# A change to a kernel

A Trainium2 kernel in raw Bass. Each change is traced through the code before it is run; then its result is given, and at the end why.

## The inputs

From the reference program:

~~~python
D_MODEL = 1024
BATCH = 1
SEQ = 1024
DEPTH = 1
N_BRANCHES = 4
BRANCH_WIDTH = D_MODEL // 4
RMS_EPS = 1e-6
CONV_WIDTH = 4
GLA_HEADS = 4
GLA_DV = BRANCH_WIDTH // GLA_HEADS
GLA_DK = GLA_DV // 2
GLA_RANK = 16
GLA_GATE_NORM = 16.0
GLA_CHUNK = 64
GLA_QK_W = GLA_HEADS * GLA_DK
GLA_V_W = GLA_HEADS * GLA_DV
LRU_WIDTH = BRANCH_WIDTH
LRU_BLOCKS = 4
LRU_C = 8.0
DIFF_HEADS = 4
DIFF_DV = BRANCH_WIDTH // DIFF_HEADS
DIFF_DH = DIFF_DV // 2
DIFF_QK_W = DIFF_HEADS * 2 * DIFF_DH
DIFF_V_W = DIFF_HEADS * DIFF_DV
Q_BLOCK = 128
GDN_HEADS = 4
GDN_DK = BRANCH_WIDTH // GDN_HEADS
GDN_DV = BRANCH_WIDTH // GDN_HEADS
GDN_CHUNK = 64
GDN_QK_W = GDN_HEADS * GDN_DK
GDN_V_W = GDN_HEADS * GDN_DV
IN_SPLITS = (GLA_QK_W, GLA_QK_W, GLA_V_W, GLA_V_W, 2 * GLA_RANK,
             LRU_WIDTH, LRU_WIDTH,
             DIFF_QK_W, DIFF_QK_W, DIFF_V_W,
             2 * GDN_QK_W + GDN_V_W, GDN_V_W, 4 * GDN_HEADS)
D_IN = sum(IN_SPLITS)
MEM_LEN = 256
XATTN_HEADS = 4
TOP_K = 2
~~~

The reference program's inputs, by name, type and shape:

~~~text
x: float32 [1, 1024, 1024]
mem: float32 [1, 256, 1024]
mix_norm: float32 [1, 1024]
w_in: float32 [1, 1024, 3120]
gla_lr_up: float32 [1, 2, 16, 128]
gla_lr_bias: float32 [1, 2, 128]
gla_norm: float32 [1, 64]
lru_conv_w: float32 [1, 4, 256]
lru_conv_b: float32 [1, 256]
lru_w_a: float32 [1, 2, 4, 64, 64]
lru_b_a: float32 [1, 2, 256]
lru_w_x: float32 [1, 2, 4, 64, 64]
lru_b_x: float32 [1, 2, 256]
lru_lambda: float32 [1, 2, 256]
diff_lq1: float32 [1, 32]
diff_lk1: float32 [1, 32]
diff_lq2: float32 [1, 32]
diff_lk2: float32 [1, 32]
diff_norm: float32 [1, 64]
gdn_conv_w: float32 [1, 4, 768]
gdn_a_log: float32 [1, 2, 4]
gdn_dt_bias: float32 [1, 2, 4]
gdn_norm: float32 [1, 64]
merge_w: float32 [1, 4, 1024, 1024]
merge_b: float32 [1, 4, 1024]
branch_up: float32 [1, 4, 256, 1024]
mix_out: float32 [1, 1024, 1024]
xattn_norm: float32 [1, 1024]
mem_norm: float32 [1, 1024]
xattn_wq: float32 [1, 1024, 1024]
xattn_wkv: float32 [1, 1024, 2048]
xattn_wo: float32 [1, 1024, 1024]
moe_norm: float32 [1, 1024]
moe_w_group: float32 [1, 1024, 4]
moe_b_group: float32 [1, 4]
moe_w_expert: float32 [1, 1024, 32]
moe_b_expert: float32 [1, 32]
moe_w1: float32 [1, 32, 1024, 512]
moe_w3: float32 [1, 32, 1024, 512]
moe_w2: float32 [1, 32, 512, 1024]
final_norm: float32 [1024]
~~~

## The kernel

This version passes the check below. Parts that the changes do not touch are left out, as marked.

~~~python
import math
from contextlib import ExitStack
import concourse.bass as bass
from concourse import mybir
P = 128
T = 1024
D = 1024
KT = D // P
TT = T // P
NH = 4
WS = 256.0
GSCALE = 1 / 16
# ... lines 13 to 18 left out
NE = 32
# ... lines 20 to 23 left out
NOV = (2 * T - 1) // P
# ... lines 25 to 29 left out
U32 = mybir.dt.uint32
# ... lines 31 to 57 left out
        self.sem, self.name, self.n, self.known, self.found = sem, name, 0, known, {}
    def mark(self, *key):
        self.n += 1
        assert key not in self.found, (self.name, key)
        self.found[key] = self.n
        return self.sem, 1
    def at(self, *key):
        if self.known is None:
            return self.sem, 1
        return self.sem, self.known[self.name][key]
    def last(self):
        return self.sem, self.n
def plan_panels(A):
# ... lines 71 to 79 left out
    def tm(name):
# ... lines 81 to 132 left out
def plan_schedule(panels):
    order = []
    at = [0]
    index = {p["name"]: i for i, p in enumerate(panels)}
# ... lines 137 to 161 left out
        for step in between:
# ... lines 163 to 197 left out
    gdn = [("fin", "diff")] + [None] * 8 + [("gdn_scal",)] + [None] * 2 + [("fin_tr", "diff")] + [None] * 2 + [("gdn_gam",)] + [None] * 2 + [("gdn_rows",)] + [None] * 2
    gdn += [("gdn_conv", "nq")] + [None] * 8 + [("gdn_silu", "nq")] + [None] * 3 + [("gdn_ss", "nq")] + [None] * 5
    gdn += [("gdn_conv", "nk"), ("gdn_norm", "nq")] + [None] * 8 + [("gdn_silu", "nk")] + [None] * 3 + [("gdn_ss", "nk")] + [None] * 5
    gdn += [("gdn_norm", "nk"), ("gdn_conv", "nv"), None, ("gdn_tm", "nk")] + [None] * 7
    gdn += [("gdn_silu", "nv"), ("gdn_first",)] + [None] * 2 + [("gdn_tm", "nv"), None]
# ... lines 203 to 218 stand in the diff
    again = [x for tt in range(TT) for x in (None, ("x_again", tt))]
    dense(*merge(3), between=[("fin", "gdn"), ("fin_gate", "gdn")] + [None] * 11 + [("early_in",), ("fin_tr", "gdn"), ("mem_again",)]
# ... lines 221 to 225 left out
    for tt in range(TT):
        late += [("norm_tile", "x1", tt)] + [None] * 3
    late += [None] * (64 + 32 + 18 - late.count(None))
    last = 2 * NH - 1
# ... lines 230 to 242 left out
def build(nc, A, out, known):
# ... lines 244 to 254 left out
    with ExitStack() as ctx:
        def sem(name):
            return ctx.enter_context(nc.semaphore(name))
        def counter(name):
            if name not in counters:
                counters[name] = Counter(sem(name), name, known)
            return counters[name]
        SB = ctx.enter_context(nc.sbuf_tensor("arena", [P, 52992], F32))
        PS = ctx.enter_context(nc.psum_tensor("psum", [P, 8, 512], F32))
        def f32(off, *shape):
            n = 1
            for s in shape:
                n *= s
            v = SB[:, off:off + n]
            if len(shape) == 2:
                v = v.rearrange("p (a b) -> p a b", b=shape[1])
            if len(shape) == 3:
                v = v.rearrange("p (a b c) -> p a b c", b=shape[1], c=shape[2])
            return v
# ... lines 274 to 283 left out
        at = [0]
# ... lines 285 to 304 left out
        BR = take(0)
# ... lines 306 to 335 left out
        LXP = SB[:, o:o + 2056].rearrange("p (a b) -> p a b", b=1028)
        LU = f32(o + 2056, 2, T)
        LG_ = f32(o + 4104, 2, T)
# ... lines 339 to 341 left out
        GQK = f32(BR, 2, T)
# ... lines 343 to 357 left out
        DQT = (f16(BR, 2, T), f16(BR + 1024, 2, T))
        DKT = (f16(BR + 2048, 2, T), f16(BR + 3072, 2, T))
# ... lines 360 to 380 left out
        UN = BR + 11776
        LQ_OFF = (UN, YP_OFF + 2048)
        LQ = [f32(o, 2048) for o in LQ_OFF]
        NLT = [[f32(o + 1024 * d, NH, P) for d in range(2)] for o in LQ_OFF]
# ... lines 385 to 391 stand in the diff
        XZC = [f32(BR + 10752 + 512 * s, 16, 32) for s in range(2)]
        INV_OFF = (BR + 8192, BR + 2048)
        NU = [f32(o, 32, 32) for o in INV_OFF]
        NUT = [f32(o + 1024, 32, 32) for o in INV_OFF]
        RAW = [SB[:, o:o + 2056].rearrange("p (a b) -> p a b", b=1028) for o in (UN, BR + 8184)]
        RAW_OF = {"nq": RAW[0], "nk": RAW[1], "nv": RAW[0]}
        NVF = f32(UN + 2056, 2, T)
        NSQ = f32(UN + 4104, 2, T)
        NZT = f32(BR + 2048, TT, 256)
        NTMP = f32(UN + 2048, TT, 256)
        assert UN + 7680 <= 52992, UN
# ... lines 403 to 412 left out
        GAS = n_gas.rearrange("p (d c h) -> p d c h", d=2, c=TT)
        GROWS = n_tmp.rearrange("p (k n) -> p k n", k=2)[0:64]
        BES = n_bes.rearrange("p (d c h) -> p d c h", d=2, c=TT)
# ... lines 416 to 442 left out
        SLOT = f32(o + 480, 2, TT)
        SLOTU = f32(o + 496, 2 * TT).bitcast(U32)
        IDX = f32(o + 512, NBLK).bitcast(U32)
# ... lines 446 to 452 stand in the diff
        XT2 = [tuple(f16(BR + 16384 + 1024 * s + 512 * q, KT, P) for q in range(2)) for s in range(2)]
        XN = [f32(H_OFF + 16384 + 1024 * tt, D) for tt in range(TT)]
# ... lines 455 to 468 left out
        r_gm, r_gs, r_m1, r_m2, r_x, r_ex, r_wm = (f32(o + 224 + 8 * j, TT) for j in range(7))
# ... lines 470 to 482 left out
        def bc(ap, *shape):
            return ap.broadcast_to(list(shape))
# ... lines 485 to 520 left out
        stack_in = [sem(f"diff_stack_in{h}") for h in range(NH)]
# ... lines 522 to 544 left out
        gates = [n for n, k in enumerate(kind_of) if k[0] == "gate" and n not in kept]
# ... lines 546 to 554 left out
        early = [n for n in gates if kind_of[n][1] == 3 and kind_of[n][2] in EARLY]
        def early_gate(kind):
            return f32(BR + 4096 * kind[3] + 512 * kind[2], 512)
        gate_out = [sem(f"early_gate_out{s}") for s in range(2)]
        gate_in = sem("early_gates_in")
        par_in = sem("params_in")
        N_PAR = 4
        x_in = [sem(f"x_in{tt}") for tt in range(TT)]
        x_again = sem("x_again")
        mem_in = sem("mem_in")
        gain_in = sem("gain_in")
        GAINS = ["x", "mem", "x1", "x2"]
# ... lines 567 to 573 stand in the diff
        inv_out = [sem(f"gdn_inv_out{b}") for b in range(2)]
        xhat_out = [sem(f"xhat_out{tt}") for tt in range(TT)]
        wr_in = sem("router_w_in")
        LAST_MM = len(kind_of) - 1
        w_in = [[sem(f"w{n}_in{half}") for half in range(2)] for n in (1, 3, 2)]
        w_hi = [sem(f"w{n}_hi") for n in (1, 3, 2)]
        w_lo = [sem(f"w{n}_lo") for n in (1, 3, 2)]
        rows_in = [sem(f"rows_in{s}") for s in range(2)]
        y_out = [sem(f"y_out{s}") for s in range(2)]
        pe_xt, pe_a1, pe_a3, pe_gt, pe_y = (sem(f"expert_pe_{n}") for n in ("xt", "a1", "a3", "gt", "y"))
        pe_used = (pe_a1, pe_a3, pe_y)
        act_sl, act_xt, act_gt, act_y = (sem(f"expert_act_{n}") for n in ("silu", "xt", "gt", "y"))
        vec_g, vec_xt, vec_gt = (sem(f"expert_vec_{n}") for n in ("g", "xt", "gt"))
        y_in = [sem(f"y_in{tt}") for tt in range(TT)]
        out_done = sem("out_done")
        spare_rows = sem("spare_rows")
        low_again = sem("low_rows_again")
        low_in = [sem(f"low_rows_in{tt}") for tt in range(TT)]
        def after(eng, semaphore, value):
            if not (isinstance(value, int) and value <= 0):
                eng.wait_ge(semaphore, value)
# ... lines 595 to 619 left out
        def make_lo(e, m, half):
            nc.vector.wait_ge(w_hi[m], 2 * e + half + 1)
            hi, lo = pieces(e, m)
            nc.vector.scalar_tensor_tensor(half_of(lo, half), half_of(XLAND[m], half), WS, half_of(hi, half),
                                           ALU.mult, ALU.subtract).then_inc(w_lo[m], 1)
        def beyond(eng, body):
            number = eng.value_load(OVI[0:1, 16:17], min_val=0, max_val=NOV)
# ... lines 627 to 633 stand in the diff
                what = step[0]
                if what == "mm":
# ... lines 636 to 652 left out
                    of = len(items) if kind[0] == "up" else len(items) // 4
# ... lines 654 to 767 left out
                elif what == "diff_qk":
                    u = step[1]
                    h, qt = divmod(u, TT)
# ... lines 771 to 794 left out
                elif what == "diff_pv":
                    u = step[1]
                    h, qt = divmod(u, TT)
# ... lines 798 to 1071 left out
            def block_beyond(e, j):
# ... lines 1073 to 1080 left out
        def _(sp):
            for step in schedule:
# ... lines 1083 to 1101 left out
                elif step[0] == "diff_stack":
# ... lines 1103 to 1109 left out
                    for m in range(2):
                        rows_of = slice(64 * (h % 2) + 32 * m, 64 * (h % 2) + 32 * m + 32)
                        for j in range(4):
                            to = slice(32 * j, 32 * j + 32)
                            sp.dma_start(KSTACK[h % 2][to, m, :], DKT[j % 2][rows_of, h // 2, :]).then_inc(stack_in[h], 16)
                            sp.dma_start(QSTACK[h % 2][to, m, :], DQT[j // 2][rows_of, h // 2, :]).then_inc(stack_in[h], 16)
                elif step[0] == "early_in":
                    sp.wait_ge(*counter("vec_fin").at("done", "gdn"))
# ... lines 1118 to 1121 left out
                elif step[0] == "x_again":
                    tt = step[1]
                    if tt == 0:
                        sp.wait_ge(*counter("pe_fin").at("tr", "gdn", 1))
# ... lines 1126 to 1145 left out
            sp.dma_start(gain_row, A["gains"][4].partition_broadcast(P)).then_inc(gain_in, 16)
            def load(e, m, done):
                for half in range(2):
                    sp.wait_ge(w_lo[m], 2 * done - 1 + half)
                    sp.dma_start(half_of(XLAND[m], half).unsqueeze(1), WSRC[m][:, bass.ds(e, 1), half * (KT, KT, KE)[m] // 2:(half + 1) * (KT, KT, KE)[m] // 2])\
                        .then_inc(w_in[m][half], 16)
            def ahead(e, s, n):
                for m in range(2):
                    if not (isinstance(e, int) and e >= NE - 2):
                        load(e + 2, m, e + 2)
# ... lines 1156 to 1168 stand in the diff
                sp.dma_start(out[tt * P:tt * P + P, :], XH_OUT[tt]).then_inc(out_done, 16)
            sp.wait_ge(out_done, 16 * TT)
        landed, n_land = {}, [0] * NLAND
        for i, p in enumerate(panels):
# ... lines 1173 to 1177 left out
        def _(act):
            S = nc.scalar
            for step in schedule:
# ... lines 1181 to 1190 left out
                elif what == "evac":
# ... lines 1192 to 1199 left out
                    if n in kept:
                        if n == kept[0]:
                            act.wait_ge(*counter("vec_gdn").at("state", TT - 1, 1))
                        S.activation(early_gate(kind), bank, ACT.Tanh, scale=0.5 / WS,
                                     bias=half_b[:, 8 * kind[1] + kind[2]:8 * kind[1] + kind[2] + 1]).then_inc(*e.mark(n))
                    elif name == "gate":
# ... lines 1206 to 1208 left out
                        elif gate_no[n] >= 2:
                            act.wait_ge(*counter("vec_evac").at(up_of(gates[gate_no[n] - 2])))
# ... lines 1211 to 1243 left out
                    elif name != "up":
# ... lines 1245 to 1251 left out
                        elif name in ("lx", "nq", "nk", "nv"):
                            base = LXP if name == "lx" else RAW_OF[name]
                            dst, src = base[:, kind[1], 2 + kind[2] * 512:2 + kind[2] * 512 + 512], bank
                        else:
                            base = {"lg": LG_, "gqk": GQK, "dq": DQT[0], "dk": DKT[0]}[name]
# ... lines 1257 to 1478 left out
                elif what == "diff_pv":
                    u = step[1]
                    h, qt = divmod(u, TT)
# ... lines 1482 to 1497 left out
                elif what == "gdn_ss":
                    s = step[1]
                    a, v, q = counter("act_gdnp"), counter("vec_gdnp"), counter("pe_gdn")
                    if s != "nv":
# ... lines 1502 to 1508 left out
                        S.activation(NSQ, NSQ, ACT.Exp, scale=-0.5, bias=lneighth if s == "nq" else 0.0).then_inc(*a.mark("rn", s))
                elif what == "gdn_tm":
                    s = step[1]
                    a, v, q = counter("act_gdnp"), counter("vec_gdnp"), counter("pe_gdn")
                    if s != "nq":
                        for j in range(4):
                            act.wait_ge(*q.at("tm", s, j))
                            S.activation((NKT if s == "nk" else NVT)[:, 2 * j:2 * j + 2, :],
                                         PS[:, 2 + j, :].rearrange("p (c n) -> p c n", c=2), ACT.Copy).then_inc(*a.mark("tm", s, j))
                elif what == "gdn_scal":
# ... lines 1519 to 1524 left out
                    S.activation(n_t[1], n_t[1], ACT.Exp).then_inc(*a.mark("e"))
                    S.activation(n_al, rows[:, R_ALOG:R_ALOG + 8], ACT.Exp).then_inc(*a.mark("al"))
                elif what == "gdn_gam":
                    a, v = counter("act_gdnp"), counter("vec_gdnp")
                    act.wait_ge(*counter("pe_gdn").at("gam"))
                    S.activation(n_eg, PS[:, 6, 0:192], ACT.Exp).then_inc(*a.mark("eg"))
                elif what == "gdn_rows":
                    a = counter("act_gdnp")
                    act.wait_ge(*counter("pe_gdn").at("rows"))
                    S.activation(GROWS[:, 0, :], PS[0:64, 6, 256:384], ACT.Copy).then_inc(*a.mark("rows"))
                    S.activation(GROWS[:, 1, :], PS[0:64, 6, 256:384], ACT.Exp).then_inc(*a.mark("egrows"))
                    act.wait_ge(*a.at("egrows"))
                    S.dma_start(A["gdn_rows"].rearrange("k r n -> r k n"), GROWS).then_inc(rows_out, 16)
                elif what == "gdn_first":
# ... lines 1539 to 1564 stand in the diff
                            for b in range(4):
                                bp = slice(32 * b, 32 * b + 32)
                                u0 = 16 * d + 4 * ((i ^ d) % 4)
                                S.activation(GDIAG[i // 4][bp, u0:u0 + 4, :], NLT[i % 2][d][bp, :, bp], ACT.Copy)\
                                    .then_inc(*a.mark("diag", i, d, b))
                elif what == "gdn_c":
                    i, part = step[1:]
                    a, v, q = (counter(f"{e}_gdn") for e in ("act", "vec", "pe"))
                    for d in range(2):
                        c = i if d == 0 else TT - 1 - i
                        if part == 0:
# ... lines 1576 to 1579 left out
                            for u in range(2):
                                r0 = 32 * d + 4 * c + 2 * u
                                S.dma_start(NQD[d][64 * u:64 * u + 64], A["gdn_rows"][1, r0:r0 + 2].partition_broadcast(64)).then_inc(eg_in, 16)
                        elif part in (2, 3):
                            rows_y, cols_y = OFF[d]
                            if part == 2:
                                act.wait_ge(*q.at("y", i, d, 6))
                                S.activation(NY[d][rows_y, :, cols_y], PS[rows_y, 2 + 3 * d, :].rearrange("p (h n) -> p h n", h=NH)[:, :, cols_y],
                                             ACT.Copy, scale=-1.0).then_inc(*a.mark("yn", i, d, 6))
                            else:
                                act.wait_ge(*q.at("zy", i, d, 6))
                                S.activation(NZ_[d][cols_y, :, rows_y], PS[cols_y, 4 + 3 * d, :].rearrange("p (h n) -> p h n", h=NH)[:, :, rows_y],
# ... lines 1592 to 1597 left out
                            act.wait_ge(*q.at("o", i, d))
                            S.activation(NO[:, c, :], PS[:, 2 + 3 * d, 0:256], ACT.Copy).then_inc(*a.mark("o", i, d))
# ... lines 1600 to 1605 stand in the diff
                    b = step[1]
                    act.wait_ge(*counter("act_gdn").at("diag", 4 * b + 3, 1, 3))
                    S.dma_start(A["gdn_diag"][b].rearrange("u (p c) -> p u c", c=32), GDIAG[b]).then_inc(diag_out[b], 16)
                elif what == "gdn_read":
# ... lines 1610 to 1614 left out
                    else:
                        act.wait_ge(*counter("act_gdn").at("dt", 1, 1))
                    for d, m in enumerate((NUT[b], NU[b])):
                        S.dma_start(m[64 * d:64 * d + 64].rearrange("p r c -> p (r c)"),
# ... lines 1619 to 1625 stand in the diff
                                        m[64 * d:64 * d + 64].rearrange("p r c -> p (r c)")).then_inc(inv_out[b], 16)
                elif what == "gdn_load":
# ... lines 1628 to 1631 left out
                    if i < 2:
                        act.wait_ge(*counter("act_gdn").at("diag", TT - 2 + i, 1, 3))
# ... lines 1634 to 1636 left out
                elif what == "gdn_load_inv":
# ... lines 1638 to 1643 left out
                    for n in range(2):
                        S.dma_start(XZC[s][:, 8 * n:8 * n + 8, :],
                                    A["gdn_inv"][b, n, 8 * k:8 * k + 8].rearrange("u (p c) -> p u c", c=32)).then_inc(lq_in[s], 16)
                elif what == "merged_pair":
# ... lines 1648 to 1654 left out
                    if (k, h) == (KT - 1, 1):
                        act.wait_ge(*counter("vec_evac").at(g_of["up", 3, KT - 1, 1]))
                        S.dma_start(gain_row, A["gains"][1].partition_broadcast(P)).then_inc(gain_in, 16)
# ... lines 1658 to 1741 left out
            def block_beyond(e, j):
# ... lines 1743 to 1746 left out
                silu(e)
                g_copy(e)
# ... lines 1749 to 1755 stand in the diff
                for tt in range(t0, t1):
                    act.wait_ge(*v.at("sum", tt))
# ... lines 1758 to 1761 left out
                S.activation(f_r[:, t0:t1], f_r[:, t0:t1], ACT.Exp, scale=-0.5).then_inc(*a.mark("r", t0))
        @block.vector
        def _(dve):
# ... lines 1765 to 1784 left out
            for step in schedule:
# ... lines 1786 to 1946 left out
                    V.tensor_tensor(l_s, l_s, l_q, ALU.add).then_inc(*v.mark("sp"))
# ... lines 1948 to 1998 left out
                    V.scalar_tensor_tensor(TA, TA, 0.0, TB, ALU.max, ALU.add).then_inc(*v.mark("sp", d))
# ... lines 2000 to 2021 left out
                    V.scalar_tensor_tensor(QT_, GQK[:, 0, :], 32 ** -0.5, TB, ALU.mult, ALU.mult).then_inc(*v.mark("qt", d))
# ... lines 2023 to 2100 left out
                elif what == "diff_qk":
                    u = step[1]
                    h, qt = divmod(u, TT)
# ... lines 2104 to 2165 left out
                elif what == "gdn_scal":
# ... lines 2167 to 2172 left out
                    for d in range(2):
                        V.tensor_tensor(t3[0][:, d], ba[:, 1, d], bc(dtb[:, d].unsqueeze(1), P, TT, NH), ALU.add).then_inc(*v.mark("a", d))
# ... lines 2175 to 2180 left out
                    V.scalar_tensor_tensor(n_t[0], n_t[0], 0.0, n_la, ALU.max, ALU.add).then_inc(*v.mark("sp"))
# ... lines 2182 to 2186 left out
                elif what == "gdn_gam":
                    v, a = counter("vec_gdnp"), counter("act_gdnp")
                    dve.wait_ge(*a.at("eg"))
                    for by_slot, by_head in ((n_gas, PS[:, 6, 0:64]), (n_bes, n_beta)):
                        for u in range(2):
                            V.tensor_copy(by_slot.rearrange("p (a u t) -> p a u t", u=2, t=2)[:, :, u, :],
                                          by_head.rearrange("p (a t u) -> p a t u", t=2, u=2)[:, :, :, u])\
                                .then_inc(*v.mark("slots" if by_slot is n_bes else "gam", u))
# ... lines 2195 to 2199 left out
                elif what == "gdn_a":
# ... lines 2201 to 2203 left out
                    for d in range(2):
                        if part == 1:
                            dve.wait_ge(*a.at("dt", i, d))
# ... lines 2207 to 2222 stand in the diff
                    if first_row == 1:
                        dve.wait_ge(diag_in[b], 32)
                        V.tensor_copy(U[0:64], UT[0:64].rearrange("p r c -> p c r")).then_inc(*v.mark("forward", b))
                        dve.wait_ge(*v.last())
                    for j in range(first_row, next_row):
                        n = 31 - j
                        part = n_tmp[:, 0:n * j].rearrange("p (r c) -> p r c", c=j)
                        V.tensor_tensor(part, bc(U[:, j + 1:32, j:j + 1], P, n, j), bc(U[:, j:j + 1, 0:j], P, n, j), ALU.mult)\
                            .then_inc(*v.mark("term", b, j))
                        dve.wait_ge(*v.last())
                        V.tensor_tensor(U[:, j + 1:32, 0:j], U[:, j + 1:32, 0:j], part, ALU.subtract).then_inc(*v.mark("row", b, j))
                        dve.wait_ge(*v.last())
                    if next_row == 31:
                        V.tensor_scalar(UT, U.rearrange("p r c -> p c r"), -1.0, None, ALU.mult).then_inc(*v.mark("turned", b))
                        dve.wait_ge(*v.last())
                        V.tensor_scalar(U, U, -1.0, None, ALU.mult).then_inc(*v.mark("negative", b))
                        dve.wait_ge(*v.last())
                        for m in (U, UT):
                            V.memset(m.rearrange("p r c -> p (r c)")[:, ::33], 1.0).then_inc(*v.mark(*(("inv", b) if m is UT else ("one", b))))
                elif what == "gdn_c":
                    i, part = step[1:]
                    v, a, q, po = (counter(f"{e}_gdn") for e in ("vec", "act", "pe", "pool"))
                    for d in range(2):
# ... lines 2246 to 2252 left out
                        elif part == 1:
                            dve.wait_ge(*q.at("zy", i, d, 5))
                            rows_y, cols_y = OFF32[d][d]
                            V.tensor_copy(NX[d][rows_y, :, cols_y], B1[rows_y, :, cols_y]).then_inc(*v.mark("x", i, d, 5))
                            for b, (rows_y, cols_y) in enumerate(OFF32[d]):
                                V.tensor_copy(NZ_[d][cols_y, :, rows_y], B2[cols_y, :, rows_y]).then_inc(*v.mark("z" if b else "z0", i, d, 5))
# ... lines 2259 to 2327 left out
            def then(instruction, *key):
                instruction.then_inc(*v.mark(*key))
                dve.wait_ge(*v.last())
# ... lines 2331 to 2333 left out
                then(V.tensor_tensor(dst, w, bc(r_wm.unsqueeze(2), P, TT, n), ALU.is_equal), *key, "one")
# ... lines 2335 to 2370 left out
            then(V.tensor_copy(IDX[:, 0:NE], PS[:, 6, 300:300 + NE]), "index")
# ... lines 2372 to 2374 left out
            def slots():
                then(V.tensor_copy(r_cnt, PS[:, 7, TT * NE:TT * NE + NE]), "count")
                then(V.tensor_scalar(r_nov, r_cnt, float(P), None, ALU.is_gt), "beyond", 1)
                for m in range(2, T // P):
                    then(V.scalar_tensor_tensor(r_nov, r_cnt, float(m * P), r_nov, ALU.is_gt, ALU.add), "beyond", m)
# ... lines 2380 to 2394 left out
                then(V.tensor_scalar(t_row, t_row, -float(P * (NE - 1)), None, ALU.add), "slot_row0")
            def gates():
                slots = SLOT.rearrange("p k t -> p (k t)")
# ... lines 2398 to 2403 left out
                then(V.tensor_tensor(r_cmp, bc(K_J.unsqueeze(2), P, 16, NE), bc(r_inc.unsqueeze(1), P, 16, NE), ALU.is_ge), "ends")
                then(V.tensor_reduce(r_ov[:, 0:16], r_cmp, AX.X, ALU.add), "owners")
                then(V.tensor_copy(r_ov[:, 16:17], r_inc[:, NE - 1:NE]), "number")
                then(V.tensor_copy(OVI, r_ov), "owners_int")
            def rows_beyond():
                then(V.tensor_tensor(T_ROW, bc(K_ROW.unsqueeze(1), P, 2 * TT, P), bc(t_row.unsqueeze(2), P, 2 * TT, P), ALU.is_equal),
                     "slot_row_one")
                then(V.tensor_tensor(t_blk, t_ge[:, :, 0:NOV], t_ge[:, :, 1:NOV + 1], ALU.subtract), "slot_block_one")
# ... lines 2412 to 2424 stand in the diff
                then(V.tensor_tensor(r_gs, r_gs, swapped, ALU.mult), "low_of_0")
                then(V.tensor_tensor(r_gm, r_gm, swapped, ALU.mult), "high_of_1")
                then(V.tensor_tensor(GATE[:, 0, :], GATE[:, 0, :], r_gs, ALU.add), "gate_low")
                then(V.tensor_tensor(GATE[:, 1, :], GATE[:, 1, :], r_gm, ALU.add), "gate_high")
            def index_beyond():
                sorted_slots()
                dve.wait_ge(*q.at("table_beyond"))
                then(V.tensor_copy(IDX[:, NE:NBLK], PS[:, 7, 300:300 + NOV]), "gates")
# ... lines 2433 to 2437 left out
            def x_copy(e, s):
                for half in range(2):
                    dve.wait_ge(act_xt, 2 * e + 1 + half)
                    ks = slice(4 * half, 4 * half + 4)
                    V.tensor_tensor(XT[s][1][:, ks, :], PS[:, half, :].rearrange("p (k n) -> p k n", k=4), XT[s][0][:, ks, :],
                                    ALU.subtract).then_inc(vec_xt, 1)
            def g_copy(e):
                dve.wait_ge(act_gt, e + 1)
                V.tensor_tensor(GUT[1], PS[:, 4, :].rearrange("p (k n) -> p k n", k=KE), GUT[0], ALU.subtract).then_inc(vec_gt, 1)
            def period(e, s, n):
                more = not known_to_be(e, NE - 1)
                if more:
# ... lines 2450 to 2455 stand in the diff
                g_mul(e)
                if more:
# ... lines 2458 to 2471 left out
            def block_beyond(e, j):
                for m in range(3):
                    make_lo(e, m, 0)
                    make_lo(e, m, 1)
                x_copy(e, 0)
# ... lines 2477 to 2483 stand in the diff
                    dve.wait_ge(y_in[tt], 16)
                    V.scalar_tensor_tensor(X[:, tt, :], YG[1][:, tt, :], GATE[:, 1, tt:tt + 1], YG[0][:, tt, :], ALU.mult, ALU.add)\
# ... lines 2486 to 2492 left out
            for tt in range(TT):
                dve.wait_ge(low_in[tt], 16)
# ... lines 2495 to 2503 left out
        def _(pool):
# ... lines 2505 to 2537 left out
            for step in schedule:
# ... lines 2539 to 2555 left out
                elif what == "lru_dir":
                    d, t = step[1:]
                    po = counter("pool_lru")
                    if d + t == 0:
                        pool.wait_ge(*c.at("zero_row"))
                        pool.wait_ge(*counter("vec_norm").at("x", "lo", TT - 1))
                        G.dma_start(YROWS[NE * P:, :].rearrange("(b p) d -> p b d", p=P),
                                    bc(ZERO_ROW.unsqueeze(1), P, NOV, D)).then_inc(spare_rows, 16)
# ... lines 2564 to 2571 left out
                elif what == "diff_pre":
# ... lines 2573 to 2575 left out
                    G.iota(DWH.bitcast(I32), pattern=[[-1, 1920]], base=896, channel_multiplier=1).then_inc(*po.mark("iota"))
# ... lines 2577 to 2590 left out
                elif what == "gdn_a":
# ... lines 2592 to 2594 left out
                    if part == 0:
                        for d in range(2):
# ... lines 2597 to 2632 stand in the diff
                    po, v, q = (counter(f"{e}_gdn") for e in ("pool", "vec", "pe"))
                    def spread(dst, of, d):
                        src = XZC[s][:, 8 * of + 4 * d:8 * of + 4 * d + 4, :]
                        return G.tensor_tensor(dst.rearrange("p h (b c) -> p h b c", b=4), bc(src.unsqueeze(2), P, NH, 4, 32),
                                               bc(blk_of.unsqueeze(1).unsqueeze(3), P, NH, 4, 32), ALU.mult)
                    if part == 0:
                        for d in range(2):
# ... lines 2640 to 2642 left out
                            spread(NX[d], d, d).then_inc(*po.mark("x", i, d))
                            spread(NZ_[d], 1 - d, d).then_inc(*po.mark("z", i, d))
                    elif part == 1:
                        for d in range(2):
                            c_ = i if d == 0 else TT - 1 - i
# ... lines 2648 to 2654 left out
                            G.tensor_tensor(NKD[d].rearrange("p t (u n) -> p (t u) n", u=2), k4, heads(EG[:, 1, d, c_, :]), ALU.mult)\
                                .then_inc(*po.mark("kd", i, d))
                elif what == "experts_first":
                    po = counter("pool_route")
                    pool.wait_ge(*counter("vec_merge").at(g_of["up", 3, KT - 1, 1]))
                    for o_, n, b_, ch in ((0, 32, 32, 0), (32, 32, 0, 0), (64, 16, 0, 0)):
                        G.iota(K_INT[:, o_:o_ + n], pattern=[[-1 if b_ else 1, n]], base=b_, channel_multiplier=ch)\
                            .then_inc(*po.mark("iota", o_))
                    G.iota(K_INT[:, 80:88], pattern=[[P, TT]], base=0, channel_multiplier=1).then_inc(*po.mark("iota_tok"))
                    G.iota(K2_INT[:, 0:NBLK + 1], pattern=[[P, NBLK + 1]], base=0, channel_multiplier=0).then_inc(*po.mark("iota_blk"))
                    G.iota(K2_INT[:, NBLK + 1:NBLK + 1 + P], pattern=[[1, P]], base=0, channel_multiplier=0).then_inc(*po.mark("iota"))
            v = counter("vec_route")
            for tt in range(TT):
                pool.wait_ge(xhat_out[tt], 16)
            pool.wait_ge(*v.at("index"))
# ... lines 2670 to 2677 stand in the diff
                pool.wait_ge(w_lo[m], 2 * NE)
                pool.wait_ge(w_hi[m], 2 * NE)
# ... lines 2680 to 2685 stand in the diff
                    with pool.If(number > j):
                        G.indirect_dma_start(XR[0], None, XH_D, bass.IndirectOffsetOnAxis(IDX[:, NE + j:NE + j + 1], 0)).then_inc(rows_in[0], 16)
# ... lines 2688 to 2729 left out
def kernel(**inputs):
# ... lines 2731 to 2740 left out
    def program(known):
        nc = _bacc.Bacc("TRN2", target_bir_lowering=False, num_devices=1)
        A = {n[3:-5]: nc.dram_tensor(n, v.shape, mybir.dt.from_np(v.dtype), kind="ExternalInput").ap()
             for n, v in arrays.items()}
        out = nc.dram_tensor("out_0_dram", (1, T, D), F32, kind="ExternalOutput").ap()
        A["gdn_lq"] = nc.dram_tensor("gdn_lq", (TT, P, 2048), F32, kind="Internal").ap()
        A["early_gates"] = nc.dram_tensor("early_gates", (2 * len(EARLY), P, 512), F32, kind="Internal").ap()
        A["gdn_rows"] = nc.dram_tensor("gdn_rows", (2, 64, P), F32, kind="Internal").ap()
        A["gdn_diag"] = nc.dram_tensor("gdn_diag", (2, 32, 4096), F32, kind="Internal").ap()
        A["gdn_inv"] = nc.dram_tensor("gdn_inv", (2, 2, 32, 4096), F32, kind="Internal").ap()
        A["xhat"] = nc.dram_tensor("xhat", (T, D), F32, kind="Internal").ap()
        A["yrows"] = nc.dram_tensor("yrows", (NBLK * P, D), F32, kind="Internal").ap()
# ... lines 2753 to 2756 left out
~~~

## The check

Each version is built for the chip and then run in the instruction-level simulator with its race detector on. The run must end, and the outputs must be finite and agree with the reference within bounds. A version can fail by a data race, a semaphore race, a deadlock, NaN or inf, wrong values, a read of memory that it has not written, or a refusal by the build. The simulator fills memory that was never written with NaN and refuses most reads of bytes that still belong to an earlier tile.

## Change 1, to the kernel above

~~~diff
--- before.py
+++ after.py
@@ -203,16 +203,20 @@
     inv = lambda b, p: [("gdn_inv", b, 3 * p + 1, 3 * p + 4)]
     gdn += [("gdn_a", 0, 0), None, None, None, None]
     for i in range(TT):
-        gdn += [("gdn_a", i, 1)] + {6: inv(0, 0), 7: inv(0, 2)}.get(i, []) + [None] + [("gdn_a", i + 1, 0), None] * (i + 1 < TT)
-        gdn += [("gdn_a", i, 2), ("gdn_out", i)] + {3: [("gdn_ship", 0)], 6: inv(0, 1), 7: [("gdn_ship", 1), None]}.get(i, []) + [None]
-        gdn += [("gdn_read", 0), None] * (i == 4) + [None] * (i >= 6)
-    for p in range(3, 10):
-        gdn += inv(0, p) + [None] * (2 + (p > 3)) + [("gdn_load", p - 7)] * (p in (7, 8)) + [("gdn_read", 1), ("gdn_inv", 1, 1, 31)] * (p == 4)
-    gdn += [("gdn_back", 0)] + [None] * 5 + [("gdn_load_inv", 0), ("gdn_load_inv", 1)] + [None] * 5
+        gdn += [("gdn_a", i, 1), None] + [("gdn_a", i + 1, 0), None] * (i + 1 < TT) + [("gdn_a", i, 2), ("gdn_out", i)]
+        gdn += {3: [("gdn_ship", 0)], 5: inv(0, 0), 6: inv(0, 1), 7: [("gdn_ship", 1)]}.get(i, []) + [None]
+        gdn += {4: [("gdn_read", 0)], 7: [None]}.get(i, [])
+    for p in range(2, 10):
+        gdn += inv(0, p) + [None] * (2 + (p == 9)) + {5: [("gdn_read", 1)], 6: [("gdn_load", 0)], 7: [("gdn_load", 1)]}.get(p, [])
+    gdn += [("gdn_back", 0)]
+    for p in range(6):
+        gdn += inv(1, p) + [None, None] + [("gdn_load_inv", 0), ("gdn_load_inv", 1)] * (p == 2)
     for i in range(TT):
         for part in range(7):
-            gdn += [("gdn_back", 1)] * ((i, part) == (0, 3))
-            gdn += [("gdn_c", i, part), None]
+            gdn += [("gdn_back", 1)] * ((i, part) == (0, 6))
+            gdn += [("gdn_c", i, part), None] + [None] * (i < 2 and part in (1, 4))
+            if i == 0 and part in (1, 2, 4, 5):
+                gdn += inv(1, 6 + (1, 2, 4, 5).index(part))
             if part == 2 and i and i + 1 < TT:
                 gdn += [("gdn_load", i + 1), ("gdn_load_inv", i + 1)]
     dense("nq", "nk", "nv", *merge(2), *[f"early{q}" for q in (1, 2)], "nz", between=gdn)
@@ -385,7 +389,9 @@
         NQT = [[f32(o + 1024 * d + 512, NH, P) for d in range(2)] for o in LQ_OFF]
         NX, NY, NZ_ = ([f32(UN + 2048 + 1536 * d + 512 * j, NH, P) for d in range(2)] for j in range(3))
         NKE, NKD, NWK, NQD, NVN = ([f32(UN + 5120 + 1280 * d + 256 * j, 2, P) for d in range(2)] for j in range(5))
-        NGR = [[f32(BR + 8192 + 1024 * j + 512 * d, NH, P) for d in range(2)] if j < 2 else (NX, NZ_)[j % 2] for j in range(TT)]
+        NGR = [f32(BR + 8192 + 1024 * j, 2, 512) if j < 2 else f32(UN + 2048, 2, 1536)[:, :, 512 * (j % 3):512 * (j % 3) + 512]
+               for j in range(TT)]
+        NDT = [[m[:, d, :].rearrange("p (h n) -> p h n", h=NH) for d in range(2)] for m in NGR]
         CH = [c for k in range(TT // 2) for c in (k, TT - 1 - k)]
         AT = [CH.index(i) for i in range(TT)]
         GDIAG = [f32(UN + 5120 + 1024 * b, 32, 32) for b in range(2)]
@@ -446,7 +452,7 @@
         OVI = f32(o + 561, 17).bitcast(I32)
         f_ss, f_r = f32(o + 580, TT), f32(o + 588, TT)
         SLOT_SORTED, swapped = f32(o + 580, 2, TT), SLOT[:, 1, :]
-        SLOT_EARLY = f32(o + 580, TT).bitcast(U32)
+        SLOT_EARLY = f32(o + 952, TT).bitcast(U32)
         K2_INT = f32(o + 600, NBLK + 1 + P).bitcast(I32)
         K2_F = f32(o + 776, NBLK + 1 + P)
         K_BLK, K_ROW = K2_F[:, 0:NBLK + 1], K2_F[:, NBLK + 1:NBLK + 1 + P]
@@ -567,7 +573,7 @@
         lq_out = [sem(f"gdn_lq_out{s}") for s in range(2)]
         lq_in = [sem(f"gdn_lq_in{s}") for s in range(2)]
         rows_out = sem("gdn_rows_out")
-        gam_in = [sem(f"gdn_gam_in{s}") for s in range(2)]
+        gam_in = [sem(f"gdn_gam_in{s}") for s in range(4)]
         eg_in = sem("gdn_eg_in")
         diag_out = [sem(f"gdn_diag_out{b}") for b in range(2)]
         diag_in = [sem(f"gdn_diag_in{b}") for b in range(2)]
@@ -627,7 +633,11 @@
             with eng.Fori(0, NOV) as j:
                 with eng.If(number > j):
                     body(j + NE, j)
-            return number
+        def beyond_in_line(eng, body):
+            number = eng.value_load(OVI[0:1, 16:17], min_val=0, max_val=NOV)
+            for j in range(NOV):
+                with eng.If(number > j):
+                    body(j + NE, j)
         @block.tensor
         def _(pe):
             for step in schedule:
@@ -1156,13 +1166,13 @@
                 if not (known_to_be(e, 0) or known_to_be(e, NE - 1)):
                     load(e + 1, 2, e + 1)
             def load_beyond(e, j):
+                for tt in range(TT):
+                    sp.wait_ge(low_in[tt], 16)
                 expert = sp.value_load(OVI[0:1, bass.ds(j, 1)], min_val=0, max_val=NE - 1)
                 for m in range(3):
                     load(expert, m, e)
             experts(sp, lambda: [load(1, m, 1) for m in range(3)], ahead, lambda: None)
             sp.wait_ge(*counter("vec_route").at("gates"))
-            for tt in range(TT):
-                sp.wait_ge(low_in[tt], 16)
             beyond(sp, load_beyond)
             for tt in range(TT):
                 sp.wait_ge(*counter("vec_final").at("out", tt))
@@ -1539,26 +1549,19 @@
                     act.wait_ge(*counter("vec_gdnp").at("conv", "nk", 1))
                     act.wait_ge(rows_out, 16)
                     for j in range(2):
-                        for d in range(2):
-                            r0 = 32 * d + 4 * CH[j]
-                            S.dma_start(NGR[j][d], A["gdn_rows"][0, r0:r0 + 4].partition_broadcast(P)).then_inc(gam_in[j], 16)
+                        S.dma_start(NGR[j], A["gdn_rows"][0].rearrange("(d c h) n -> c d (h n)", d=2, h=NH)[CH[j]].partition_broadcast(P))\
+                            .then_inc(gam_in[j], 16)
                 elif what == "gdn_a":
                     i, part = step[1:]
                     a, v, q, po = (counter(f"{e}_gdn") for e in ("act", "vec", "pe", "pool"))
                     if part == 0:
+                        for j in range(2, 4) if i == 0 else ():
+                            act.wait_ge(*counter("act_gdnp").at("tm", "nv", 3))
+                            S.dma_start(NGR[j], A["gdn_rows"][0].rearrange("(d c h) n -> c d (h n)", d=2, h=NH)[CH[j]].partition_broadcast(P))\
+                                .then_inc(gam_in[j % 4], 16)
                         for d in range(2):
                             act.wait_ge(*po.at("low", i, d))
-                            if i:
-                                act.wait_ge(*v.at("qt", i - 1, d))
-                            else:
-                                act.wait_ge(*counter("act_gdnp").at("tm", "nv", 3))
-                            S.activation(NY[d], NGR[i][d], ACT.Exp).then_inc(*a.mark("dt", i, d))
-                        j = i + 2
-                        for d in range(2):
-                            if j < TT:
-                                act.wait_ge(*(a.at("dt", j - 2, d) if j >= 4 else counter("act_gdnp").at("tm", "nv", 3)))
-                                r0 = 32 * d + 4 * CH[j]
-                                S.dma_start(NGR[j][d], A["gdn_rows"][0, r0:r0 + 4].partition_broadcast(P)).then_inc(gam_in[j % 2], 16)
+                            S.activation(NDT[i][d], NDT[i][d], ACT.Exp).then_inc(*a.mark("dt", i, d))
                     elif part == 2:
                         for d in range(2):
                             act.wait_ge(*v.at("lt", i, d))
@@ -1600,6 +1603,10 @@
                 elif what == "gdn_out":
                     i = step[1]
                     act.wait_ge(*counter("vec_gdn").at("qt", i, 1))
+                    j = i + 3
+                    if 4 <= j < TT:
+                        S.dma_start(NGR[j], A["gdn_rows"][0].rearrange("(d c h) n -> c d (h n)", d=2, h=NH)[CH[j]].partition_broadcast(P))\
+                            .then_inc(gam_in[j % 4], 16)
                     for d in range(2):
                         S.dma_start(A["gdn_lq"][i ^ d, :, 1024 * d:1024 * d + 1024], LQ[i % 2][:, 1024 * d:1024 * d + 1024]).then_inc(lq_out[i % 2], 16)
                 elif what == "gdn_ship":
@@ -1619,7 +1626,7 @@
                                     A["gdn_diag"][b, 16 * d:16 * d + 16].rearrange("u (b f) -> (u b) f", b=4)).then_inc(diag_in[b], 16)
                 elif what == "gdn_back":
                     b = step[1]
-                    act.wait_ge(*counter("pool_gdn" if b else "vec_gdn").at("inv", b))
+                    act.wait_ge(*counter("vec_gdn").at("inv", b))
                     for n, m in enumerate((NU[b], NUT[b])):
                         for d in range(2):
                             S.dma_start(A["gdn_inv"][b, n].rearrange("(k e h) (b f) -> e k (h b) f", e=2, h=NH, b=4)[d],
@@ -1749,7 +1756,7 @@
                 y_copy(e, 0, j + NE // 2)
             experts(act, lambda: x_copy(0, 0), period, lambda: y_copy(NE - 1, 1, NE // 2 - 1))
             act.wait_ge(*v.at("gates"))
-            beyond(act, block_beyond)
+            beyond_in_line(act, block_beyond)
             a, v = counter("act_final"), counter("vec_final")
             S.preload_act_table_set(LN_EXP)
             for t0, t1 in BATCHES:
@@ -2207,16 +2214,16 @@
                             if i >= 2:
                                 dve.wait_ge(*a.at("diag", i - 2, d, 3))
                                 dve.wait_ge(lq_out[s], 32 * (i // 2))
-                            V.tensor_tensor(NLT[s][d], NY[d], bc(BES[:, d, CH[i], :].unsqueeze(2), P, NH, P), ALU.mult)\
+                            V.tensor_tensor(NLT[s][d], NDT[i][d], bc(BES[:, d, CH[i], :].unsqueeze(2), P, NH, P), ALU.mult)\
                                 .then_inc(*v.mark("dt1", i, d))
                             dve.wait_ge(*v.last())
                             BB = PS[:, 3 + 3 * s:5 + 3 * s, :]
                             for u in range(2):
                                 dve.wait_ge(*q.at("qk", i, u))
-                            for n, (of, to, by) in enumerate((("lt", NLT[s][d], NLT[s][d]), ("qt", NQT[s][d], NY[d]))):
+                            for n, (of, to, by) in enumerate((("lt", NLT[s][d], NLT[s][d]), ("qt", NQT[s][d], NDT[i][d]))):
                                 to, by = (m.rearrange("p (u t) n -> p u (t n)", u=2) for m in (to, by))
                                 V.tensor_tensor(to, BB[:, :, 256 * n:256 * n + 256], by, ALU.mult).then_inc(*v.mark(of, i, d))
-                elif what == "gdn_inv" and not step[1]:
+                elif what == "gdn_inv":
                     b, first_row, next_row = step[1:]
                     v = counter("vec_gdn")
                     U, UT = NU[b], NUT[b]
@@ -2412,13 +2419,14 @@
                 for k in range(2):
                     blk = t_blk[:, k * TT:k * TT + TT, :]
                     then(V.tensor_tensor(blk, blk, bc(K_TOK.unsqueeze(2), P, TT, NOV), ALU.mult), "table_beyond" if k else "table_beyond0")
+            def early_slots():
+                then(V.tensor_tensor(SLOT_SORTED[:, 0, :], SLOT[:, 0, :], SLOT[:, 1, :], ALU.min), "slot_low")
+                then(V.tensor_scalar(r_x, SLOT_SORTED[:, 0, :], float(P * (NE - 1) - 1), None, ALU.min), "slot_early")
+                then(V.tensor_copy(SLOT_EARLY, r_x), "slots_early_int")
             def sorted_slots():
-                then(V.tensor_tensor(SLOT_SORTED[:, 0, :], SLOT[:, 0, :], SLOT[:, 1, :], ALU.min), "slot_low")
                 then(V.tensor_tensor(SLOT_SORTED[:, 1, :], SLOT[:, 0, :], SLOT[:, 1, :], ALU.max), "slot_high")
                 then(V.tensor_copy(SLOTU, SLOT_SORTED.rearrange("p k t -> p (k t)")), "slots_int")
                 then(V.tensor_tensor(swapped, SLOT[:, 0, :], SLOT[:, 1, :], ALU.is_gt), "swapped")
-                then(V.tensor_scalar(SLOT[:, 0, :], SLOT_SORTED[:, 0, :], float(P * (NE - 1) - 1), None, ALU.min), "slot_early")
-                then(V.tensor_copy(SLOT_EARLY, SLOT[:, 0, :]), "slots_early_int")
                 then(V.tensor_tensor(GATE[:, 0, :], r_gm, swapped, ALU.mult), "low_of_1")
                 then(V.tensor_tensor(GATE[:, 1, :], r_gs, swapped, ALU.mult), "high_of_0")
                 then(V.tensor_scalar(swapped, swapped, -1.0, 1.0, ALU.mult, ALU.add), "not_swapped")
@@ -2450,6 +2458,7 @@
                     make_lo(e + 1, 0, 0)
                     make_lo(e + 1, 0, 1)
                 if known_to_be(e, NE - 2):
+                    early_slots()
                     gates()
                 if known_to_be(e, NE - 1):
                     rows_beyond()
@@ -2477,7 +2486,7 @@
                 g_mul(e)
                 g_copy(e)
             experts(dve, first_rows, period, index_beyond)
-            beyond(dve, block_beyond)
+            beyond_in_line(dve, block_beyond)
             v, a = counter("vec_final"), counter("act_final")
             def sums(t0, t1):
                 for tt in range(t0, t1):
@@ -2597,36 +2606,12 @@
                             c_ = CH[i]
                             if i == 0:
                                 pool.wait_ge(*counter("vec_gdnp").at("gam", 1))
-                            pool.wait_ge(gam_in[i % 2], 32 * (i // 2) + 32)
-                            G.tensor_tensor(NGR[i][d], NGR[i][d], bc(GAS[:, d, c_, :].unsqueeze(2), P, NH, P), ALU.subtract)\
+                            pool.wait_ge(gam_in[i % 4], 16 * (i // 4) + 16)
+                            G.tensor_tensor(NDT[i][d], NDT[i][d], bc(GAS[:, d, c_, :].unsqueeze(2), P, NH, P), ALU.subtract)\
                                 .then_inc(*po.mark("diff", i, d))
                             pool.wait_ge(*po.last())
-                            G.affine_select(out=NGR[i][d], in_=NGR[i][d], compare_op=ALU.is_ge, fill=-10000.0, base=0,
+                            G.affine_select(out=NDT[i][d], in_=NDT[i][d], compare_op=ALU.is_ge, fill=-10000.0, base=0,
                                             pattern=[[0, NH], [-1 if d else 1, P]], channel_multiplier=1 if d else -1).then_inc(*po.mark("low", i, d))
-                elif what == "gdn_inv" and step[1]:
-                    b, first_row, next_row = step[1:]
-                    po = counter("pool_gdn")
-                    U, UT = NU[b], NUT[b]
-                    if first_row == 1:
-                        pool.wait_ge(diag_in[b], 32)
-                        pool.wait_ge(*counter("act_gdn").at("dt", TT - 1, 1))
-                        G.tensor_copy(U[0:64], UT[0:64].rearrange("p r c -> p c r")).then_inc(*po.mark("forward", b))
-                        pool.wait_ge(*po.last())
-                    for j in range(first_row, next_row):
-                        n = 31 - j
-                        part = NX[0].rearrange("p h n -> p (h n)")[:, 0:n * j].rearrange("p (r c) -> p r c", c=j)
-                        G.tensor_tensor(part, bc(U[:, j + 1:32, j:j + 1], P, n, j), bc(U[:, j:j + 1, 0:j], P, n, j), ALU.mult)\
-                            .then_inc(*po.mark("term", b, j))
-                        pool.wait_ge(*po.last())
-                        G.tensor_tensor(U[:, j + 1:32, 0:j], U[:, j + 1:32, 0:j], part, ALU.subtract).then_inc(*po.mark("row", b, j))
-                        pool.wait_ge(*po.last())
-                    if next_row == 31:
-                        G.tensor_scalar(UT, U.rearrange("p r c -> p c r"), -1.0, None, ALU.mult).then_inc(*po.mark("turned", b))
-                        pool.wait_ge(*po.last())
-                        G.tensor_scalar(U, U, -1.0, None, ALU.mult).then_inc(*po.mark("negative", b))
-                        pool.wait_ge(*po.last())
-                        for m in (U, UT):
-                            G.memset(m.rearrange("p r c -> p (r c)")[:, ::33], 1.0).then_inc(*po.mark(*(("inv", b) if m is UT else ("one", b))))
                 elif what == "gdn_c":
                     i, part = step[1:]
                     s = i % 2
@@ -2670,8 +2655,7 @@
             for e in range(NE):
                 after(pool, pe_xt, 2 * (e - 1))
                 G.indirect_dma_start(XR[e % 2], None, XH_D, bass.IndirectOffsetOnAxis(IDX[:, e:e + 1], 0)).then_inc(rows_in[e % 2], 16)
-            pool.wait_ge(*v.at("gates"))
-            number = pool.value_load(OVI[0:1, 16:17], min_val=0, max_val=NOV)
+            pool.wait_ge(*v.at("slots_early_int"))
             pool.wait_ge(y_out[1], 16 * (NE // 2 - 1))
             pool.wait_ge(y_out[0], 16 * NE // 2)
             for m in range(2):
@@ -2680,6 +2664,8 @@
             for tt in range(TT):
                 G.indirect_dma_start(YG[0][:, tt, :], None, YROWS[0:P * (NE - 1), :], bass.IndirectOffsetOnAxis(SLOT_EARLY[:, tt:tt + 1], 0))\
                     .then_inc(low_in[tt], 16)
+            pool.wait_ge(*v.at("gates"))
+            number = pool.value_load(OVI[0:1, 16:17], min_val=0, max_val=NOV)
             pool.wait_ge(y_out[1], 16 * NE // 2)
             with pool.If(number > 0):
                 for j in range(NOV):
~~~

### Trace

1. Hunks in order.
 - Schedule: `gdn_inv` steps for b=0 move to i=5, 6 and p=2..9. b=1 is cut into p=0..9, of which p=6..9 are spread into `gdn_c` of i=0. `gdn_back 1` moves from (0,3) to (0,6).
 - `NGR` becomes [P,2,512] views, with slots j%3 of UN+2048..UN+5120; `NDT` names the halves.
 - `SLOT_EARLY` moves from o+580 to o+952.
 - `gam_in` goes from two to four semaphores.
 - `beyond_in_line` unrolls the overflow loop for ACT and DVE; `return number` goes.
 - SP `low_in` waits move into `load_beyond`.
 - ACT: one DMA per j, with Exp in place on `NDT`; loads for j=4..7 sit in `gdn_out`.
 - `gdn_back` waits on `vec_gdn`.
 - DVE reads `NDT[i][d]`, and runs `gdn_inv` for both b.
 - `early_slots` runs at e=NE-2, with `r_x` as scratch.
 - Pool: new `gam_in` counts, its `gdn_inv` removed, and gathers wait on `slots_early_int` before `gates`.

2. DMA shape. `rearrange("(d c h) n -> c d (h n)", d=2, h=NH)` on (64,128) gives c=8, d=2, 512. Index `CH[j]` picks row 32d+4·CH[j]+h, the old `r0 = 32 * d + 4 * CH[j]` rows. The broadcast is [128,2,512], equal to the destination. Slot 2 ends at UN+2048+1536+1536 = UN+5120, where `GDIAG` begins. The addresses agree.

3. Are reused slots overwritten early? j%3 gives j=2→2, 3→0, 4→1, 5→2, 6→0, 7→1. j=2,3 are issued at `gdn_a` (0,0) after `tm nv 3`. That is the wait under which the old code wrote NX, NY and NZ over the old `NVF`. `j = i + 3` with `4 <= j` fires at i=1..4. At i=1, j=4 takes slot 1, so far unused. At i=2, j=5 takes slot 2 after `at("qt", 2, 1)`, the last DVE read of `NDT[2]`. At i=3, j=6 follows qt 3; at i=4, j=7 follows qt 4. DVE marks d=0 before d=1, so the count covers both halves.

4. Semaphore counts. Each `gam_in[j % 4]` gets 16 for j and 16 for j+4; the wait is `16 * (i // 4) + 16`, so 16 for i=0..3 and 32 for i=4..7. Could j=4 feed the wait of i=0? It is issued after qt(1,1), which follows dt(1), which follows Pool's `low` of 1, later on Pool than its wait for i=0. The same chain holds for the other three. The DMA page of the Trainium skill warns about two DMAs in flight on one semaphore; here the second is issued only after the first has been consumed.

5. In-place Exp. Pool writes diff and then low, and ACT waits `po.at("low", i, d)`. DVE waits `a.at("dt", i, d)` in part 1 before `dt1`. The dropped `qt(i-1)` wait guarded the shared `NY`, no longer written here. Loads arrive before need: j=7 is issued at out(4), while `gdn_a(7,0)` follows part 1 of 6. No cycle.

6. Does `gdn_read 0` overwrite `NDT[0]`/`NDT[1]`? `NU[0]` is BR+8192 and `NUT[0]` is BR+9216, exactly those buffers. The printed wait is only ACT's own `dt(1,1)`, formerly the last reader; DVE now reads the buffers later. But the step stands after `gdn_out(4)` on the ACT queue, which already waited for qt(4,1), past DVE's i=0 and i=1 reads. The queue wait closes it.

7. Removed Pool block: it took along `diag_in[1]` and `dt(TT-1,1)`. Pool next writes NX, NZ in `gdn_c` part 0, over slots 0 and 2, and NKD[1] at UN+6656..6912 over `GDIAG[1]`. The spread reads `XZC`, filled by ACT DMAs counted on `lq_in`; the exact Pool wait is in a left-out line that the diff does not touch. Those DMAs are issued after `gdn_out(7)` waited for qt(7,1) and after `gdn_read 1`, whose source needs `diag_out[1]`. The order is therefore inherited.

8. DVE inverse, b=1. Rows: p=0 starts at 1, p=9 is 28..31, and (1,2,4,5) map to p=6,7,8,9. Keys carry b, so no `mark` repeats. n·j is at most 15·16=240, and `n_tmp` holds 256 by its `k=2` view with P. Operands start at partition 0 and lie in SBUF. `at("inv", 1)` now comes from DVE, matching `gdn_back`. At (0,6) ACT waits for DVE, whose earlier parts need only ACT's earlier parts. The first b=1 reader is load_inv(2) at (1,2), later.

9. `NZT` shares BR+2048 with `NU[1]`; does the later back step collide with the nz evacuation? Counting spacers, the old total from i=0 on is 27+20+10+56=113, and the new is 24+17+12+60=113. `gdn_back 1` has 60 before it in the old list and 61 in the new. load_inv(2) waits on its data long before the closing "nz" panel. The evacuation lines are left out, but the position hardly moves.

10. `SLOT_EARLY`. NOV=2047//128=15; with NBLK=NE+NOV=47, `K2_F` spans o+776..o+952, so o+952 is the first word after it. The arena boundary of that block is left out. The old alias on `SLOT_SORTED[0]` had to go, since `sorted_slots` reads it after the early copy exists. `early_slots` writes `SLOT_SORTED[0]` at o+580..588, below `K2_INT` at o+600 and past OVI's end at o+578. `sorted_slots` later makes the max before it overwrites `swapped`. `r_x` is not read by any printed later line.

11. Pool gathers before "gates". They still wait `slots_early_int`, y_out[1] at 240, y_out[0] at 256, and w_lo, w_hi at 64, so rows of experts 0..30 are in DRAM and the landings are consumed. What else might lie under `YG[0]` up to "gates", such as `T_ROW`, is in left-out lines. `slots()` precedes `gates()`; no printed line between `early_slots` and `sorted_slots` changes SLOT.

12. Overflow. SP waits `low_in` before each load, so no weight overwrites a gather in flight; with number 0, nothing is loaded. ACT and DVE use integer e=32+j, giving the same waits as the loop, for example `2 * e + half + 1`. Pool already uses `with pool.If(number > j)` inside a Python loop. No printed caller uses the dropped return value.

13. Weighing. No certain fault appears. The riskiest new accesses are the `gdn_read 0` write over in-place `NDT[1]`, closed by `act.wait_ge(*counter("vec_gdn").at("qt", i, 1))` at i=4, and the earlier low-row gathers, guarded by the w_lo and w_hi waits with their overlay unprinted. A pass is forecast; a race is the main alternative.

Verdict before the run: it passes the check (chance of passing: 77 in 100).

### Result

The version passed the check. It also gave the right result on a Trainium2 chip.

## Why change 1 passed

A near version failed with a semaphore race:

~~~text
SemaphoreRace: Activation (I-13038) increments semaphore 132:gdn_gam_in0 from 16 to 32 and is not ordered after Pool (I-19115)'s wait for it >= 16, which can be met by Activation (I-13021) (incremented it to 16) and also by this update: on hardware the wait may pass after either.
~~~

From that version to this one (the hunks that bear on the fault; one other is left out):

~~~diff
--- before.py
+++ after.py
@@ -574,5 +574,5 @@
         lq_in = [sem(f"gdn_lq_in{s}") for s in range(2)]
         rows_out = sem("gdn_rows_out")
-        gam_in = [sem(f"gdn_gam_in{s}") for s in range(2)]
+        gam_in = [sem(f"gdn_gam_in{s}") for s in range(4)]
         eg_in = sem("gdn_eg_in")
         diag_out = [sem(f"gdn_diag_out{b}") for b in range(2)]
@@ -1556,11 +1556,8 @@
                     a, v, q, po = (counter(f"{e}_gdn") for e in ("act", "vec", "pe", "pool"))
                     if part == 0:
-                        for j in (2, 3) if i == 0 else (i + 3,) if i + 3 < TT else ():
-                            if j < 5:
-                                act.wait_ge(*counter("act_gdnp").at("tm", "nv", 3))
-                            else:
-                                act.wait_ge(*v.at("qt", j - 3, 1))
+                        for j in range(2, 4) if i == 0 else ():
+                            act.wait_ge(*counter("act_gdnp").at("tm", "nv", 3))
                             S.dma_start(NGR[j], A["gdn_rows"][0].rearrange("(d c h) n -> c d (h n)", d=2, h=NH)[CH[j]].partition_broadcast(P))\
-                                .then_inc(gam_in[j % 2], 16)
+                                .then_inc(gam_in[j % 4], 16)
                         for d in range(2):
                             act.wait_ge(*po.at("low", i, d))
@@ -1607,4 +1604,8 @@
                     i = step[1]
                     act.wait_ge(*counter("vec_gdn").at("qt", i, 1))
+                    j = i + 3
+                    if 4 <= j < TT:
+                        S.dma_start(NGR[j], A["gdn_rows"][0].rearrange("(d c h) n -> c d (h n)", d=2, h=NH)[CH[j]].partition_broadcast(P))\
+                            .then_inc(gam_in[j % 4], 16)
                     for d in range(2):
                         S.dma_start(A["gdn_lq"][i ^ d, :, 1024 * d:1024 * d + 1024], LQ[i % 2][:, 1024 * d:1024 * d + 1024]).then_inc(lq_out[i % 2], 16)
@@ -2606,5 +2607,5 @@
                             if i == 0:
                                 pool.wait_ge(*counter("vec_gdnp").at("gam", 1))
-                            pool.wait_ge(gam_in[i % 2], 16 * (i // 2) + 16)
+                            pool.wait_ge(gam_in[i % 4], 16 * (i // 4) + 16)
                             G.tensor_tensor(NDT[i][d], NDT[i][d], bc(GAS[:, d, c_, :].unsqueeze(2), P, NH, P), ALU.subtract)\
                                 .then_inc(*po.mark("diff", i, d))
~~~

The place most easily broken is the reload of the gamma rows. The load for j=2 is issued before Pool is known to have passed its wait for j=0.

In the near version `gam_in` had two semaphores. `gdn_first` brought `gdn_gam_in0` to 16 with j=0. Then `gdn_a` (0,0) issued j=2 on `gam_in[j % 2]`, behind only the `tm nv 3` wait and ahead of `act.wait_ge(*po.at("low", i, d))`. Pool's wait for i=0 was `16 * (i // 2) + 16`, that is 16. This fits the message: Activation raises the semaphore from 16 to 32, unordered after Pool's wait for 16. The rule is the message's; the DMA page of the Trainium skill describes the same hazard for two DMAs in flight on one semaphore.

Here j=0..3 each have their own semaphore. The second increments, j=4..7, are issued in `gdn_out` i=1..4 after `at("qt", i, 1)`, which follows Pool's waits for i=0..3. The old kernel issued j=2 after the `low` waits of i=0.

The near version also asked for `v.at("qt", j - 3, 1)`, with j=5 at i=2, ahead of the Exp marking `dt` 2, which `qt` 2 needs. That reads as a deadlock, which the message does not report; the move to `gdn_out` removes it.

The trace in hindsight. Step 4 decided it: four semaphores, waits of 16 then 32, and the qt, dt, `low` chain behind each second increment. All of that recounts correctly, as do the 113 spacers and 60 against 61 in step 9.

Some steps rested on left-out lines: step 6 on which `b` the `else` of `gdn_read` serves, step 7 on Pool's `lq_in` wait, step 8 on what the `gdn_c` parts need, step 9 on the nz evacuation, step 10 on the room after o+952, step 11 on where `slots()` is called and what lies under `YG[0]`. The pass settles these for the simulator's check; the correct chip run adds one run on hardware.

To carry over. When DMA loads are issued earlier or merged on shared semaphores, check for each semaphore that its next increment is ordered after the consumer's wait for the previous count, or after the increments which that wait counted, starting with the prologue loads.
